# A change to a kernel

A Trainium2 kernel in raw Bass. Each change is traced through the code before it is run; then its result is given, and at the end why.

## The inputs

From the reference program:

~~~python
D_MODEL = 2048
BATCH = 1
SEQ = 256
DEPTH = 1
D_MIX = D_MODEL
HG_DK = 128
HG_DV = 128
HG_WIDTH = D_MIX // 2
HG_HEADS = HG_WIDTH // HG_DV
HG_QK = HG_HEADS * HG_DK
GDN_DK = 128
GDN_DV = 128
GDN_WIDTH = D_MIX - HG_WIDTH
GDN_HEADS = GDN_WIDTH // GDN_DV
GDN_QK = GDN_HEADS * GDN_DK
CONV_K = 4
CHUNK = 64
D_FF = 4 * D_MODEL
N_MOD = 6
EPS = 1e-6
HG_COLS = 2 * HG_QK + 2 * HG_WIDTH
GDN_CONV_CH = 2 * GDN_QK + GDN_WIDTH
GDN_COLS = GDN_CONV_CH + GDN_WIDTH + 2 * GDN_HEADS
IN_COLS = HG_COLS + GDN_COLS
D_CONV = D_MODEL // 2
CONV_WIDTH = 3
N_HEADS = 16
N_KV_HEADS = 4
HEAD_DIM = 64
D_ATTN = N_HEADS * HEAD_DIM
D_KV = N_KV_HEADS * HEAD_DIM
WINDOW = 128
BLOCK = 128
ROPE_THETA = 10000.0
N_BRANCH = 2
D_FF_2 = 5632
SPLIT_SIZES = (D_CONV, D_CONV, D_CONV, D_ATTN, D_KV, D_KV, D_MODEL, D_MODEL)
SPLIT_POINTS = tuple(int(p) for p in np.cumsum(SPLIT_SIZES)[:-1])
D_IN_PROJ = int(sum(SPLIT_SIZES))
_drawn_inputs = setup_inputs
def setup_inputs(seed=0):
    out = dict(first_inputs(seed))
    for name, value in second_inputs(seed + 1).items():
        if name != "x":
            out[name + "_2"] = value
    return out
def setup_inputs(seed=0):
    import zlib
    import numpy as np
    out = dict(_drawn_inputs(seed))
    spreads = {}
    factors = {'post_mix_norm': 2.689,
     'pre_ffn_norm': 2.752,
     'post_ffn_norm': 2.962,
     'hg_norm': 3.445,
     'gdn_norm': 4.327,
     'norm_mix_g_2': 3.163,
     'b_gate_2': 8.0,
     'sink_logits_2': 64.0,
     'norm_ffn_g_2': 15.54,
     'ffn_conv_b_2': 15.13,
     'norm_final_g_2': 7.946}
    for name, (base, spread) in spreads.items():
        noise = np.random.default_rng([zlib.crc32(name.encode()), seed]).standard_normal(out[name].shape)
        drawn = base * np.exp(spread * noise) if base else spread * noise
        out[name] = __import__('jax').numpy.asarray(drawn.astype(out[name].dtype))
    for name, factor in factors.items():
        out[name] = (out[name] * factor).astype(out[name].dtype)
    return out
~~~

## The kernel

This version passes the check below. Parts that the changes do not touch are left out, as marked.

~~~python
from contextlib import ExitStack
import numpy as np
import concourse.bass as bass
from concourse import mybir
F32 = mybir.dt.float32
F32R = mybir.dt.float32r
U32 = mybir.dt.uint32
ALU = mybir.AluOpType
ACT = mybir.ActivationFunctionType
AX = mybir.AxisListType
P = 128
SEQ = 256
NT = SEQ // P
D = 2048
KT = D // P
CH = 512
PK = 2
# ... lines 18 to 23 stand in the diff
EARLY_AT = [(c, 2 * q + j) for q in range(4) for c in range(3) for j in range(2)]
HEADS = 8
GH = 4
GROUPS = HEADS // GH
UN = GH * NT
LEVELS = 7
HALF = P // 2
EPS = 1e-6
LOWEST = -87.0
FF1 = 4 * D
FF2 = 5632
AH, AKV, AD = 16, 4, 64
HG_COLS = 4096
CONV_COLS = 3072
C_ID = 0
C_UP = C_ID + P
# ... lines 40 to 44 left out
ROW_TILES = [
    [("c", KT), ("pre_mix", KT), ("pre_ffn", KT), ("mix2", KT), ("ffn2", KT), ("lb", 2 * HEADS), ("conv_a", 24),
# ... lines 47 to 95 left out
KEPT = {_x[0]: (PAIR_OF[_n], PAIR_OF[:_n + 1].count(PAIR_OF[_n])) for _n, _x in enumerate(CHUNKS)}
def ada_steps():
# ... lines 98 to 104 left out
    assert len(shift) == len(scale) == len(gate) == 2 * KT
# ... lines 106 to 109 left out
GDN_TILES = (["q", "k", "v", "sq", "sk", "grow", "beta", "kk", "qk", "kt", "vt", "p0"]
             + [f"{x}{n}" for n in range(1, LEVELS) for x in ("p", "mod", "xp", "px")
                if (n, x) != (LEVELS - 1, "xp") and (x != "mod" or n == LEVELS - 2)]
# ... lines 113 to 119 left out
TWO_STEPS = sum(_n for _x, _c, _n in SECOND)
TWO_AT, TWO_END, CHUNK_AT = [], {}, {}
for _k, (_x, _c, _n) in enumerate(SECOND):
    TWO_AT += [(_k, _j) for _j in range(_n)]
    TWO_END[len(TWO_AT) - 1] = _k
    CHUNK_AT[(_x, _c)] = _k
# ... lines 126 to 128 left out
TURN_STEP = {_n + 4: SECOND[_k][1] for _n, _k in TWO_END.items() if SECOND[_k][0] == "oo"}
TILE = {}
# ... lines 131 to 139 left out
_number("mod", ["t0", "t1", "t2", "t3"])
_number("gs", ["ab", "abt", "g"])
for _k in range(GROUPS):
    _number(f"gdn{_k}", GDN_TILES)
for _k in range(GROUPS):
    _number(f"hg{_k}", HG_TILES)
# ... lines 146 to 157 left out
def two_blocks(nc, ins, consts, out, probe=None):
    a = ins
    with ExitStack() as ctx:
        def sem(name):
            return ctx.enter_context(nc.semaphore(name))
# ... lines 163 to 170 left out
        early = [at(f"early{n}", [4, CH], 80 + 8 * n if n < 4 else 125 + 8 * n) for n in range(EARLY)]
        early_first = [at(f"early_first{n}", [4, CH], 32 + 8 * (n - 4)) if n >= 4 else early[n] for n in range(EARLY)]
        w_hi = at("w_hi", [RAW, PK, CH], 16, F32R)
        w_lo = at("w_lo", [RAW, PK, CH], 32, F32R)
        op_a = [at("op_a_hi", [KT, SEQ], 48, F32R), at("op_a_lo", [KT, SEQ], 64, F32R)]
        op_b = [[at(f"op_b{n}{x}", [KT // 2, SEQ], 80 + 16 * n + 8 * k, F32R) for k, x in enumerate(("_hi", "_lo"))]
# ... lines 177 to 180 left out
        ones = at("ones", [P], 124.5)
        X = at("X", [NT, D], 125)
        acc = at("acc", [2, D], 141)
# ... lines 184 to 191 left out
        X_T = at("X_T", [KT, SEQ], 173)
# ... lines 193 to 196 left out
        XO = at("XO", [NT, D], 189)
# ... lines 198 to 202 left out
        ab_raw = at("ab_raw", [KT, 16], 194)
        ab_hi = at("ab_hi", [KT, 16], 195, F32R)
        ab_lo = at("ab_lo", [KT, 16], 196, F32R)
# ... lines 206 to 213 left out
        op_c = [at("op_c_hi", [KT, SEQ], 141, F32R), at("op_c_lo", [KT, SEQ], 157, F32R)]
# ... lines 215 to 235 left out
        used = [0]
        def tiny(n):
            used[0] += n
            assert used[0] <= 256
            return small[:, used[0] - n:used[0]]
        c_act, scale_m, shift_m, scale_f, shift_f = (tiny(KT) for _ in range(5))
        lb, one_lb, tmp16 = tiny(HEADS), tiny(HEADS), tiny(KT)
# ... lines 243 to 261 left out
            return bank[:, 2 * n:2 * n + 2, :]
        def side(n):
            if TILE[("mod", 0, "t0")] <= n <= TILE[("gs", 0, "g")]:
                return 0
            return (n + (n >= TILE[("op1", 0, "t0")]) + (n >= TILE[("op3", 0, "t0")])) % 2
        def half(n):
            return bank[:, 6:8, :] if side(n) == 0 else bank[:, 4:6, :]
        def flat(n):
            return half(n).rearrange("p b n -> p (b n)")
        loaded = sem("loaded")
        rows_zeroed = sem("rows_zeroed")
        x_landed = sem("x_landed")
        late = sem("late")
        ab_landed = sem("ab_landed")
        landed = [sem(f"landed{n}") for n in range(RAW)]
        ada_landed = [sem(f"ada_landed{n}") for n in range(2)]
# ... lines 278 to 283 stand in the diff
        taken = [sem(f"pair{n}_taken") for n in range(3)]
        made = sem("made")
        ones_set = sem("ones_set")
        act_step = sem("act_step")
        dve_step = sem("dve_step")
        cols_ready = sem("cols_ready")
        c_floor = sem("c_floor")
        c_exp = sem("c_exp")
        lb_sub = sem("lb_sub")
        lb_exp = sem("lb_exp")
        mod_ready = sem("mod_ready")
        norm_src = sem("norm_src")
        rms_raw = sem("rms_raw")
        xn_ready = sem("xn_ready")
        h32_ready = sem("h32_ready")
        op_hi = sem("op_hi")
# ... lines 300 to 314 left out
                                            "es", "pv")}
        gate = {n: sem("gate_" + n) for n in ("e", "m", "made", "hi", "lo")}
        f2 = {n: sem("f2_" + n) for n in ("made", "cva", "cvg", "e", "h", "hi", "lo", "sum")}
        fin = {n: sem("fin_" + n) for n in ("out", "rest")}
        block = ctx.enter_context(nc.Block())
        class Steps:
            def __init__(self, eng, s):
                self.eng, self.s, self.n = eng, s, 0
            def link(self, ins):
                ins.then_inc(self.s, 1)
                self.n += 1
                self.eng.wait_ge(self.s, self.n)
            def mark(self, ins):
                ins.then_inc(self.s, 1)
                self.n += 1
            def wait(self):
# ... lines 331 to 336 stand in the diff
            raw_landed(act, s, j)
            if isinstance(g, int) and g + gj < RAW:
                pass
            else:
                act.wait_ge(w_used, g + gj - RAW + 1)
            nc.scalar.activation(w_hi[:, gj % RAW], raw[:, j % RAW], ACT.Copy).then_inc(hi_ready, 1)
        def split_lo(dve, g, gj, j):
            dve.wait_ge(hi_ready, g + gj + 1)
            nc.vector.tensor_tensor(w_lo[:, gj % RAW], raw[:, j % RAW], w_hi[:, gj % RAW].bitcast(F32),
                                    ALU.subtract).then_inc(lo_ready, 1)
        def piece(pe, g, gj, hi, lo, kt, where, first, last):
            s = gj % RAW
            pe.wait_ge(hi_ready, g + gj + 1)
            for k in range(PK):
                for t in range(NT):
# ... lines 352 to 355 left out
            for k in range(PK):
                for t in range(NT):
                    mm = nc.tensor.matmul(where[:, t], hi(kt + k, slice(t * P, (t + 1) * P)), w_lo[:, s, k],
                                          start=False, stop=last and k == PK - 1)
            mm.then_inc(w_used, 1)
# ... lines 361 to 369 left out
        def load(sp, s, j, src):
            sp.dma_start(raw[:, j % RAW], src).then_inc(landed[j % RAW], 16)
# ... lines 372 to 380 left out
        KP = KT // PK
# ... lines 382 to 395 left out
        row_src = {
            "c": a["c"][0].rearrange("(r n) -> r n", n=P),
            "pre_mix": a["pre_mix_norm"][0].rearrange("(r n) -> r n", n=P),
            "pre_ffn": a["pre_ffn_norm"][0].rearrange("(r n) -> r n", n=P),
            "mix2": a["norm_mix_g_2"][0].rearrange("(r n) -> r n", n=P),
            "ffn2": a["norm_ffn_g_2"][0].rearrange("(r n) -> r n", n=P),
            "lb": a["hg_lb_logits"].rearrange("a h n -> (a h) n"),
            "conv_a": a["conv_a_w_2"][0].rearrange("k (r n) -> (k r) n", n=P),
            "hg_norm": a["hg_norm"],
            "gdn_norm": a["gdn_norm"],
            "gdn_conv": a["gdn_conv_w"][0].rearrange("k (r n) -> (k r) n", n=P),
            "ffn_conv0": a["ffn_conv_w_2"][0, 0].rearrange("(r n) -> r n", n=P),
            "ffn_conv1": a["ffn_conv_w_2"][0, 1].rearrange("(r n) -> r n", n=P),
            "ffn_conv2": a["ffn_conv_w_2"][0, 2].rearrange("(r n) -> r n", n=P),
            "ffn_bias": a["ffn_conv_b_2"][0].rearrange("(r n) -> r n", n=P),
# ... lines 411 to 417 stand in the diff
            c = ADA_COLS[k // (2 * KT)] + h * 2 * CH
            return w_ada[kt * P:(kt + 1) * P, c:c + 2 * CH]
        def win_piece(n):
            if n < EARLY_STEPS:
                c, k = EARLY_AT[n]
                return w_piece(w_in, PK * k, CHUNKS[c][1])
            if n < GEMM["out"]:
                return w_piece(w_in, PK * (n % KP), CHUNKS[n // KP][1])
            m = n - GEMM["out"]
            return w_piece(w_out, PK * (m % 4) + (KT // 2 if m < 16 else 0), CH * (m // 4 % 4))
        @block.sync
        def _(sp):
            def load_w(name, sn, gn, j, src):
                sp.wait_ge(lo_ready, gn + j - RAW + 1)
                load(sp, sn, j, src)
            sp.dma_start(table[:], consts).then_inc(loaded, 16)
            sp.wait_ge(rows_zeroed, 1)
            for r, tile in enumerate(ROW_TILES):
                k = 0
                for name, n in tile:
                    sp.dma_start(rows[k:k + n, r], row_src[name]).then_inc(loaded, 16)
                    k += n
            sp.dma_start(a_log, bcast(a["gdn_a_log"][0], HEADS)).then_inc(loaded, 16)
            sp.dma_start(dt_b, bcast(a["gdn_dt_bias"][0], HEADS)).then_inc(loaded, 16)
            sp.dma_start(sink, bcast(a["sink_logits_2"][0], AH)).then_inc(loaded, 16)
            sp.dma_start(X[:], x_in).then_inc(x_landed, 16)
            sp.dma_start(ab_raw[:], w_in[:, HG_COLS + 4096:HG_COLS + 4112].rearrange("(k p) n -> p k n", p=P)) \
                .then_inc(ab_landed, 16)
# ... lines 446 to 452 stand in the diff
                sp.dma_start(early_at(n)[:], w_ada[4 * P * r:4 * P * (r + 1), c0:c0 + CH].rearrange("(k p) n -> p k n", p=P)) \
                    .then_inc(early_landed[n % EARLY], 16)
            def load_in(n):
                if n >= RAW:
                    sp.wait_ge(lo_ready, n - RAW + 1)
                load(sp, 0, n, win_piece(n))
            for n in range(32):
                load_early(n)
                for m in EARLY_LOADS.get(n, ()):
                    load_in(m)
            def load_ada(k, dst):
                sp.wait_ge(ada_used, ADA_BASE + k - 1)
                sp.dma_start(dst[:, k % 2], ada_piece(k)).then_inc(ada_landed[k % 2], 16)
            for n in range(EARLY_DONE - RAW, STEPS):
                if n + RAW < STEPS:
# ... lines 468 to 470 left out
                if n == GEMM["out"]:
                    sp.wait_ge(w_used, GEMM["out"])
                    sp.dma_start(X0[:], x_in).then_inc(x_landed, 16)
                if n == HG_FIRST + GROUPS * HG_STAGES + 2:
                    sp.wait_ge(hg["lo"], GROUPS)
                    sp.dma_start(gate_rows[:, 0], bcast(a["b_ada"][0, 2 * D:3 * D], D)).then_inc(late, 16)
                    sp.dma_start(gate_rows[:, 1], bcast(a["post_mix_norm"][0], D)).then_inc(late, 16)
# ... lines 478 to 480 left out
            sp.wait_ge(norm_src, NT)
            sp.dma_start(gate_rows_f[:, 0], bcast(a["b_ada"][0, 5 * D:6 * D], D)).then_inc(late, 16)
            sp.dma_start(gate_rows_f[:, 1], bcast(a["post_ffn_norm"][0], D)).then_inc(late, 16)
            a0 = 3 * 2 * KT
            for k in range(a0, a0 + 2):
                load_ada(k, ada_raw_f)
            def ffn_loads(i):
                si = s - 8 + 16 * i
                for k in range(KP):
                    load_w("ffn", si, si, k, w_piece(w_ff1, PK * k, CH * i))
                    if k in (4, 5):
                        h = k - 4
                        sp.wait_ge(ada_used, ADA_BASE + a0 + 2 * i + h - 1)
                        r = w_ada[i * P:(i + 1) * P, :] if isinstance(i, int) else w_ada[bass.ds(i * P, P), :]
                        sp.dma_start(ada_raw_f[:, h], r[:, 5 * D + 2 * CH * h:5 * D + 2 * CH * (h + 1)]) \
# ... lines 496 to 499 left out
            with sp.Fori(1, FF1 // CH) as i:
# ... lines 501 to 505 left out
            def gate_bias(n):
                b = a["b_gate_2"][0]
                for x in range(2):
                    sp.dma_start(gbias[n % 2][:, x], bcast(b[D * x + CH * n:D * x + CH * (n + 1)], CH)).then_inc(late, 16)
            for n in range(TWO_STEPS):
                load_w("two", g, g, n, two_piece(n))
                if n == CONV_STEP - 2:
                    sp.wait_ge(att["lo"], 2)
                    gate_bias(0)
                    gate_bias(1)
                for m in (2, 3):
                    if n == 8 * CHUNK_AT[("zb", 1)] + 8 + 24 * (m - 2) + 6:
                        sp.wait_ge(taken[CHUNK_AT[("zb", m - 2)] % 2], two_uses(CHUNK_AT[("zb", m - 2)]) + 1)
# ... lines 519 to 523 left out
            with sp.Fori(1, FF2 // CH) as i:
# ... lines 525 to 531 left out
            sp.dma_start(fin_norm[:], bcast(a["norm_final_g_2"], D)).then_inc(late, 16)
# ... lines 533 to 535 left out
            for h in range(2):
                for t, s in ((0, fin["out"]), (1, fin["rest"])):
                    part = slice(D // 2 * h, D // 2 * (h + 1))
                    sp.wait_ge(s, h + 1)
                    sp.dma_start(o_out[:, t, part], XO[:, t, part]).then_inc(stored, 16)
            sp.wait_ge(stored, 16 * 2 * NT)
        @block.tensor
        def _(pe):
            reader = [None, None]
            def tile_free(n):
                if reader[side(n)] is not None:
                    pe.wait_ge(*reader[side(n)])
            def tile_done(mm, n, s, value):
                mm.then_inc(made, 1)
                reader[side(n)] = (s, value)
            def units(n, fn, s, value, count=UN):
                tile_free(n)
                for u in range(count):
                    mm = fn(u, flat(n)[:, u * P:(u + 1) * P])
                tile_done(mm, n, s, value)
            def turned(o, src):
                return nc.tensor.transpose(o, src, ident)
            def mul(o, l, r):
                return nc.tensor.matmul(o, l, r, start=True, stop=True)
            pe.wait_ge(loaded, N_LOADED)
            n = TILE[("rows", 0, "rows")]
            units(n, lambda u, o: turned(o, rows[:, u]), cols_ready, 1, 7)
            def column_sums(n, src, done):
                tile_free(n)
# ... lines 565 to 577 stand in the diff
                n = TILE[("op0", 0, f"t{q}")]
# ... lines 579 to 584 stand in the diff
                units(n, lambda u, o: turned(o, XN[:, u % NT, (4 * q + u // NT) * P:(4 * q + u // NT + 1) * P]),
                      h32_ready, 4 + q + 1)
            def turn_rows(k, q):
                n = TILE[(f"op{k}", 0, f"t{q}")]
                units(n, lambda u, o: turned(o, X[:, u % NT, (4 * q + u // NT) * P:(4 * q + u // NT + 1) * P]),
                      op_lo, 4 * k + q + 1)
            def first_chunk(g, where, k):
                if k == 3:
                    pe.wait_ge(op_lo, 15)
                for j in range(KP):
                    if k == 1 and j == 1:
                        turn_normed(3)
                    if k == 3 and j == 2:
                        pe.wait_ge(taken[SECOND_LAST % 2], two_uses(SECOND_LAST) + 1)
                        turn_rows(3, 3)
                    pe.wait_ge(op_lo, 4 * k + j // 2 + 1)
# ... lines 601 to 603 left out
            QF, KF, VF, E, GM, MT, QK, CT, X_, XT, PP, VB, KG, QD = gd_t
# ... lines 605 to 609 left out
            def decay_stages():
# ... lines 611 to 614 left out
                tile_free(n)
                for kt in range(KT):
# ... lines 617 to 619 left out
                    mm = nc.tensor.matmul(o, ab_lo[:, kt], op_a[0][:, kt], start=False, stop=kt == KT - 1)
                tile_done(mm, n, gd["abt"], 1)
# ... lines 622 to 624 left out
                tile_free(n)
                for t in range(NT):
                    mm = nc.tensor.transpose(flat(n)[:, t * 16:(t + 1) * 16], abt[0:16, t * P:(t + 1) * P], ident[0:16, 0:16])
                tile_done(mm, n, gd["ab"], 1)
# ... lines 629 to 634 left out
                tile_free(n)
                for t in range(NT):
                    mm = mul(flat(n)[:, t * HEADS:(t + 1) * HEADS], upper, log_a[:, t])
                tile_done(mm, n, gd["g"], 1)
                yield
                yield
            def gdn_stages(g):
# ... lines 642 to 651 left out
                def square_sums(x):
                    W("sq", x + 1, 2)
                    n, src = T(("sq", "sk")[x]), [CT, X_][x]
                    tile_free(n)
                    for b in range(2):
                        mm = mul(half(n)[:, b], ones[:], src[:, 4 * b:4 * b + 4].rearrange("p u n -> p (u n)"))
                    tile_done(mm, n, gd["lnp"], 2 * g + x + 1)
# ... lines 659 to 674 left out
                units(T("kk"), lambda u, o: mul(o, KF[:, u], QD[:, u]), gd["kk"], g + 1)
                units(T("qk"), lambda u, o: mul(o, KF[:, u], QF[:, u]), gd["qk"], g + 1)
# ... lines 677 to 685 left out
                for lev in range(1, LEVELS - 1):
# ... lines 687 to 689 left out
                    units(T(f"p{lev}"), lambda u, o: mul(o, ct[:, u], X_[:, u]), gd["p"], (LEVELS - 1) * g + lev)
                    if lev == LEVELS - 2:
                        pe.wait_ge(ada_used, ADA_BASE + 2 * KT * (g + 1))
# ... lines 693 to 695 left out
                    units(T(f"xp{lev}"), lambda u, o: mul(o, XT[:, u], PP[:, u]), gd["xx"], (LEVELS - 2) * g + lev)
                    units(T(f"px{lev}"), lambda u, o: mul(o, PP[:, u], XT[:, u]), gd["x"], LEVELS * g + lev + 1)
# ... lines 698 to 701 left out
                units(T(f"p{lev}"), lambda u, o: mul(o[HALF:, :HALF], CT[:HALF, u, HALF:], X_[:HALF, u, :HALF]),
# ... lines 703 to 705 left out
                units(T(f"px{lev}"), lambda u, o: mul(o[:HALF, HALF:], PP[HALF:, u, :HALF], XT[HALF:, u, HALF:]),
# ... lines 707 to 710 left out
                units(T("u"), lambda u, o: mul(o, XT[:, u], VB[:, u]), gd["u"], g + 1)
                W("kg")
                units(T("wt"), lambda j, o: mul(o, KG[:, j], XT[:, NT * j + 1]), gd["wt"], g + 1, GH)
                yield
                W("u")
                units(T("s1"), lambda j, o: mul(o, KG[:, GH + j], PP[:, NT * j]), gd["s1"], g + 1, GH)
# ... lines 717 to 719 left out
                units(T("ws"), lambda j, o: mul(o, E[:, j], E[:, GH + j]), gd["vn"], g + 1, GH)
# ... lines 721 to 724 left out
                def gd_out(u, o):
                    j, t = u // NT, u % NT
                    mm = nc.tensor.matmul(o, QK[:, u], PP[:, u], start=True, stop=t == 0)
                    if t == 1:
                        mm = nc.tensor.matmul(o, QD[:, j], E[:, GH + j], start=False, stop=True)
                    return mm
# ... lines 731 to 736 left out
            def hg_stages(g):
# ... lines 738 to 744 left out
                for lev in range(LEVELS):
                    pe.wait_ge(hg["qe"], LEVELS * g + lev + 1)
                    pe.wait_ge(hg["ke"], LEVELS * g + lev + 1)
                    if lev < LEVELS - 1:
                        units(T(f"lev{lev}"), lambda u, o: mul(o, KE[lev % 2][:, u], QE[lev % 2][:, u]),
                              hg["pred"], (LEVELS + 1) * g + lev + 1)
                    else:
                        units(T(f"lev{lev}"), lambda u, o: mul(o[:HALF, HALF:], KE0[:, u, :HALF], QE0[:, u, HALF:]),
                              hg["pred"], (LEVELS + 1) * g + lev + 1)
                    yield
                units(T("diag"), lambda u, o: mul(o, K[:, u], Q[:, u]), hg["pred"], (LEVELS + 1) * (g + 1))
# ... lines 756 to 762 left out
                units(T("s1"), lambda j, o: mul(o, KE0[:, GH + j], i_in(NT * j)), hg["s1"], g + 1, GH)
# ... lines 764 to 767 left out
                def hg_out(u, o):
                    j, t = u // NT, u % NT
                    mm = nc.tensor.matmul(o, A[:, u], i_in(u), start=True, stop=t == 0)
                    if t == 1:
                        mm = nc.tensor.matmul(o, QE0[:, j], QE0[:, GH + j], start=False, stop=True)
                    return mm
# ... lines 774 to 779 left out
            def gate_sums(name, q, src, ada, done, halves=(0, 1)):
                pe.wait_ge(ada_used, ada)
                for h in halves:
                    n = TILE[(name, 0, q + str(h))]
                    tile_free(n)
                    for b in range(2):
                        mm = mul(half(n)[:, b], ones[:], src[:, (2 * h + b) * CH:(2 * h + b + 1) * CH])
                    tile_done(mm, n, gt_ready, done + h)
            def stages():
                for _ in range(FIRST - 9):
                    yield
                yield from decay_stages()
                yield
                yield
                for g in range(GROUPS):
                    yield from gdn_stages(g)
                for g in range(GROUPS):
                    yield from hg_stages(g)
                for _ in range(GT_STEP - HG_FIRST - GROUPS * HG_STAGES):
                    yield
                gate_sums("gt", "m", acc_w, ADA_BASE + 6 * KT, 1)
            stage = stages()
            hi, lo = of(op_a)
            for n in range(STEPS):
                if n < EARLY_STEPS:
# ... lines 805 to 814 stand in the diff
                    c, k = n // KP, n % KP
                    if k == 0:
                        pe.wait_ge(taken[c % 2], PAIR_OF[:c].count(c % 2))
                    piece(pe, 0, n, hi, lo, PK * k, pair(c % 2), k == 0, k == KP - 1)
                else:
                    c, k = (n - GEMM["out"]) // 4, n % 4
                    if k == 0:
                        pe.wait_ge(taken[c % 2], USES["out"][c % 2] + c // 2)
                    if k == 0 and c % 4 == 0:
                        s = gd if c < 4 else hg
                        pe.wait_ge(s["hi"], GROUPS)
                        pe.wait_ge(s["lo"], GROUPS)
                    piece(pe, 0, n, *of_b(8 if c < 4 else 0), PK * k, pair(c % 2), k == 0, k == 3)
                next(stage, None)
            next(stage, None)
            for q in range(3):
                turn_normed(q)
            u_ff = USES["ffn"]
            def turn_block(src, s):
                for kt in range(4):
                    for t in range(NT):
                        mm = turned(flat(0)[:, kt * SEQ + t * P:kt * SEQ + (t + 1) * P], src[:, t, kt * P:(kt + 1) * P])
                mm.then_inc(s, 1)
            def up(i, g):
                pe.wait_ge(taken[2], u_ff[2] + i - 1)
                chunk(pe, g, 0, of(op_a), KT, pair(2))
# ... lines 841 to 869 left out
            gate_sums("gt2", "f", acc_f, ADA_BASE + 8 * KT, 3, (0,))
            down(FF1 // CH - 1, g0 + 248, 0, begin=lambda: gate_sums("gt2", "f", acc_f, ADA_BASE + 8 * KT, 3, (1,)))
# ... lines 872 to 875 left out
            def attention_stages():
# ... lines 877 to 887 left out
                for b in range(8):
                    kv, t = b // 2, b % 2
                    n = TILE[("att", 0, f"sc{b}")]
                    tile_free(n)
                    for par in range(2):
                        part = slice(AD * par, AD * par + AD)
                        for x in range(2):
                            pr = 2 * kv + x
                            mm = mul(half(n)[:, par, x * SEQ:(x + 1) * SEQ], QTs[pr // 4][part, NT * (pr % 4) + t],
                                     KTs[part, NT * kv:NT * kv + NT].rearrange("p t n -> p (t n)"))
                    tile_done(mm, n, att["s"], b + 1)
# ... lines 899 to 905 left out
                    tile_free(n)
                    for u in range(4):
                        for kb in range(2):
                            v = proj2[:, kb, 8 * CH + 256 + kv * AD:8 * CH + 256 + (kv + 1) * AD]
                            mm = nc.tensor.matmul(flat(n)[:, u * AD:(u + 1) * AD], PT[b % 2][:, 2 * u + kb], v,
                                                  start=kb == 0, stop=kb == 1)
                    tile_done(mm, n, att["pv"], b + 1)
# ... lines 913 to 972 left out
            def up2(i, g, turn=None):
# ... lines 974 to 976 left out
                else:
                    chunk(pe, g, 0, of(op_a), KT, pair(2))
# ... lines 979 to 1017 left out
        def _(act):
# ... lines 1019 to 1037 left out
            def rms(src, junk, *waits):
# ... lines 1039 to 1042 left out
                st.link(f(r_a, sq_sum, ACT.Ln, scale=1.0 / D, bias=eps))
# ... lines 1044 to 1054 left out
            def squares(src, c, into):
                part = slice(CH * c, CH * (c + 1))
                if squared[0]:
                    act.wait_ge(sq_part, squared[0])
                st.link(f(into[:, 0:CH], src[:, 0, part], ACT.Square, accum_out=parts[:, 0, c:c + 1]))
                f(into[:, 0:CH], src[:, 1, part], ACT.Square, sq_part, accum_out=parts[:, 1, c:c + 1])
                squared[0] += 1
            def root(n):
                act.wait_ge(sq_ready, n)
                st.link(f(r_a, sq_sum, ACT.Ln, scale=1.0 / D, bias=eps))
# ... lines 1065 to 1076 left out
            for q in range(4):
                n = TILE[("op0", 0, f"t{q}")]
                take(n)
                f(X_T[:, 4 * q:4 * q + 4].rearrange("p k n -> p (k n)"), flat(n), ACT.Copy, xt_ready)
# ... lines 1081 to 1084 left out
            def finish_heads(s, g, T, squares, sq, dst):
# ... lines 1086 to 1089 left out
                st.link(f(hrstd, hsum, ACT.Ln, scale=1.0 / P, bias=eps))
# ... lines 1091 to 1098 left out
            QF, KF, VF, E, GM, MT, QK, CT, X_, XT, PP, VB, KG, QD = gd_t
# ... lines 1100 to 1102 left out
            def decay_stages():
# ... lines 1104 to 1116 left out
                f(gs_t2, gs_t2, ACT.Ln, gd["lz"], bias=ones[:, 0:1])
# ... lines 1118 to 1123 left out
            def gdn_stages(g):
# ... lines 1125 to 1142 left out
                def inverse_norm(x, name, e):
                    take(T(name))
                    f(tile(e), flat(T(name)), ACT.Ln, gd["lnp"], bias=eps)
# ... lines 1146 to 1299 left out
            st.link(f(r_a, sq_sum, ACT.Ln, scale=1.0 / D, bias=eps))
# ... lines 1301 to 1348 left out
            def attention_stages():
# ... lines 1350 to 1359 left out
                for b in range(8):
                    yield
                    act.wait_ge(att["mx"], b + 1)
                    for x in range(4):
                        sc = S[b % 2][:, 2 * x:2 * x + 2].rearrange("p u n -> p (u n)")
                        ins = f(sc, sc, ACT.Exp, bias=k_nm[:, 4 * (b % 2) + x:4 * (b % 2) + x + 1],
# ... lines 1366 to 1482 left out
            for h in range(2):
                part = XO[:, 1, D // 2 * h:D // 2 * (h + 1)]
                f(part, part, ACT.Copy, fin["rest"], scale=r_n[:, 1:2])
        @block.vector
        def _(dve):
# ... lines 1488 to 1495 left out
            def tt(out_, x, y, op, s=None):
                ins = v.tensor_tensor(out_, x, y, op)
                return ins if s is None else ins.then_inc(s, 1)
            def sigmoid_tail(t):
                st.link(v.tensor_scalar(t, t, 1.0, None, ALU.add))
                st.link(v.reciprocal(t, t))
            v.memset(eps, EPS)
            v.memset(ones[:], 1.0).then_inc(ones_set, 1)
# ... lines 1504 to 1511 left out
            st.link(tt(c_act, col("c"), tmp16, ALU.mult))
            dve.wait_ge(lb_exp, 2)
            st.link(tt(one_lb, lb, one_lb, ALU.add))
            st.link(v.reciprocal(one_lb, one_lb))
            st.link(tt(lb, lb, one_lb, ALU.mult))
            st.link(v.tensor_scalar(one_lb, lb, -1.0, 1.0, ALU.mult, ALU.add))
            def add_ada(kt, src, dst, first=False):
                if first:
                    v.tensor_scalar(dst, src, kt, None, ALU.mult).then_inc(ada_used, 1)
                else:
                    v.scalar_tensor_tensor(out=dst, in0=src, scalar=kt, in1=dst, op0=ALU.mult, op1=ALU.add).then_inc(ada_used, 1)
            def add_woven_ada(k):
                kt, h = k % (2 * KT) // 2, k % 2
                dve.wait_ge(ada_landed[h], 16 * (k // 2) + 16)
                if kt:
                    dve.wait_ge(ada_used, ADA_BASE + k - 1)
                add_ada(c_act[:, kt:kt + 1], ada_raw[:, h], acc_w[:, 2 * CH * h:2 * CH * (h + 1)], kt == 0)
            def newton(k, r=None, done=None):
                if not k:
                    dve.wait_ge(rms_raw, 1)
                st.link(v.tensor_scalar(r_ms, sq_sum, 1.0 / D, EPS, ALU.mult, ALU.add))
# ... lines 1533 to 1535 left out
                st.link(v.tensor_scalar(r_b, r_b, -0.5, 1.5, ALU.mult, ALU.add))
# ... lines 1537 to 1541 left out
            def gather(n):
                dve.wait_ge(sq_part, 4 * n)
                v.tensor_reduce(sq_sum, parts, AX.X, ALU.add).then_inc(sq_ready, 1)
# ... lines 1545 to 1559 left out
            def operand(name, k, r, scale, shift):
                dve.wait_ge(rms_raw, r + 1)
                newton(r)
                def normed(q):
                    part = slice(CH * q, CH * (q + 1))
                    for t in range(NT):
                        ins = v.tensor_scalar(XN[:, t, part], X[:, t, part], r_n[:, t:t + 1], None, ALU.mult)
                    ins.then_inc(xn_ready, 1)
                def modulated(q):
# ... lines 1569 to 1572 left out
                    for kt in range(4):
                        x = 4 * q + kt
                        src = flat(n)[:, kt * SEQ:(kt + 1) * SEQ]
                        ins = v.tensor_scalar(H32[:, q % 2, kt], src, scale[:, x:x + 1], shift[:, x:x + 1],
                                              ALU.mult, ALU.add)
# ... lines 1578 to 1586 left out
                modulated(2)
                for j in (4, 5):
                    split_lo(dve, GEMM["ffn"], j, j)
                low_rows(k, 2, H32[:, 0])
                modulated(3)
                for j in (6, 7):
                    split_lo(dve, GEMM["ffn"], j, j)
                low_rows(k, 3, H32[:, 1])
            bias = col("b_ada")
            def add_shift(n, c0, shift, b0, s):
                tt(shift, flat(n)[:, c0:c0 + KT], bias[:, b0:b0 + KT], ALU.add, s)
            def add_scale(n, c0, scale, b0, gain, done):
                tt(scale, flat(n)[:, c0:c0 + KT], bias[:, b0:b0 + KT], ALU.add, mod_ready)
                dve.wait_ge(mod_ready, done)
                st.link(v.scalar_tensor_tensor(out=scale, in0=scale, scalar=1.0, in1=gain, op0=ALU.add, op1=ALU.mult))
            def add_early(n):
# ... lines 1603 to 1621 stand in the diff
                dve.wait_ge(xt_ready, q + 1)
                for kt in range(4 * q, 4 * q + 4):
                    ins = v.tensor_scalar(X_T[:, kt], X_T[:, kt], scale_m[:, kt:kt + 1], shift_m[:, kt:kt + 1],
                                          ALU.mult, ALU.add)
                ins.then_inc(h32_ready, 1)
            def early_low(q):
                low_rows(0, q, X_T[:, 4 * q:4 * q + 4])
            def early_split(*pieces):
                for n in pieces:
                    split_lo(dve, 0, n, n)
            newton(0)
# ... lines 1633 to 1638 stand in the diff
            early_low(0)
            add_early(5)
            early_split(4, 5)
            add_early(6)
            early_split(6)
            add_early(7)
            early_split(7)
            add_early(8)
            early_operand(1)
            add_early(9)
            early_low(1)
            early_split(8, 9)
            add_early(10)
            early_split(10, 11)
            add_early(11)
# ... lines 1654 to 1667 left out
            def finish_heads(name, s, g, T, squares, sq, res, dst):
                dve.wait_ge(s[sq], g + 1)
                v.tensor_reduce(hsum, squares[:], AX.X, ALU.add).then_inc(s["ss"], 1)
# ... lines 1671 to 1686 left out
            QF, KF, VF, E, GM, MT, QK, CT, X_, XT, PP, VB, KG, QD = gd_t
            def blocks(t, lev):
                return tile(t).rearrange("p (b n) -> p b n", n=2 << lev)
            def hg_stages(g):
# ... lines 1691 to 1699 left out
                for j in range(GH):
                    h = g * GH + j
                    ins = v.tensor_scalar(D1[:, NT * j:NT * j + NT], D0[:, NT * j:NT * j + NT], one_lb[:, h:h + 1],
                                          lb[:, h:h + 1], ALU.mult, ALU.add)
                ins.then_inc(hg["f"], 1)
                dve.wait_ge(hg["f"], g + 1)
                st.link(v.tensor_scalar(K[:], D1[:], -1.0, 1.0, ALU.mult, ALU.add))
                yield
                dve.wait_ge(hg["lf"], g + 1)
                for u in range(UN):
                    ins = v.tensor_tensor_scan(B[:, u], ones[:], D0[:, u], 0.0, ALU.mult, ALU.add)
# ... lines 1711 to 1766 left out
            def decay_stages():
# ... lines 1768 to 1774 left out
                st.link(tt(gs_t1, ab[:, :, 0:HEADS], dt_b.unsqueeze(1).to_broadcast(per_head), ALU.add))
# ... lines 1776 to 1782 left out
                st.link(v.scalar_tensor_tensor(out=gs_t1, in0=gs_t1, scalar=0.0, in1=gs_t2, op0=ALU.max, op1=ALU.add))
# ... lines 1784 to 1793 left out
            def add_modulation(g):
                n = TILE[(f"gdn{g}", 0, "mod5")]
                take(n)
                if g == 0:
                    add_shift(n, 0, shift_f, 3 * KT, mod_ready)
                else:
                    add_scale(n, 0, scale_f, 4 * KT, col("pre_ffn"), 6)
            def gdn_stages(g):
# ... lines 1802 to 1815 left out
                for x, (name, c) in enumerate((("q", QF), ("k", KF), ("v", VF))):
                    W("tap", x + 1, 3)
                    src, dst = flat(T(name)).rearrange("p (j n) -> p j n", j=GH), tile(c).rearrange("p (j n) -> p j n", j=GH)
                    for tap in (2, 1, 0):
                        back = 3 - tap
                        for j in range(GH):
                            w = taps[:, 24 * tap + HEADS * x + g * GH + j:24 * tap + HEADS * x + g * GH + j + 1]
                            ins = v.scalar_tensor_tensor(out=dst[:, j, back:], in0=src[:, j, :SEQ - back], scalar=w,
                                                         in1=dst[:, j, back:], op0=ALU.mult, op1=ALU.add)
# ... lines 1825 to 1906 left out
            def gate_row(name, q, dst, rows_, landed_late):
                dve.wait_ge(late, landed_late)
                for h in range(2):
                    n = TILE[(name, 0, q + str(h))]
                    take(n)
                    part = slice(1024 * h, 1024 * (h + 1))
                    tt(dst[:, part], flat(n), rows_[:, 0, part], ALU.add, gt_ready)
                    dve.wait_ge(gt_ready, (1 if q == "m" else 3) + h)
                    st.link(tt(dst[:, part], dst[:, part], rows_[:, 1, part], ALU.mult))
                    yield
            def times_gate(src, c, gate_):
                d = src[:, :, CH * c:CH * (c + 1)]
                st.mark(tt(d, d, gate_[:, CH * c:CH * (c + 1)].unsqueeze(1).to_broadcast([P, NT, CH]), ALU.mult))
# ... lines 1920 to 1932 left out
            def add_out(c):
# ... lines 1934 to 1936 left out
                tt(d, d, pair(c % 2), ALU.add, taken[c % 2])
# ... lines 1938 to 1956 left out
            for t in range(NT):
                v.scalar_tensor_tensor(out=X[:, t], in0=Y1[:, t], scalar=r_n[:, t:t + 1], in1=X0[:, t],
                                       op0=ALU.mult, op1=ALU.add).then_inc(norm_src, 1)
# ... lines 1960 to 1967 left out
            def add_down(dst, i, c, g):
                x = (c + 1) % 2
                dve.wait_ge(w_used, g)
                tt(dst[:, :, CH * c:CH * (c + 1)], dst[:, :, CH * c:CH * (c + 1)], pair(x), ALU.add, taken[x])
# ... lines 1972 to 1977 left out
            def add_ffn_ada(kt, h, first=False):
                a0 = 6 * KT
                dve.wait_ge(ada_landed[h], 16 * (a0 // 2 + kt) + 16)
                if not first:
                    dve.wait_ge(ada_used, ADA_BASE + a0 + 2 * kt + h - 1)
                add_ada(c_act[:, kt:kt + 1] if isinstance(kt, int) else c_act[:, bass.ds(kt, 1)], ada_raw_f[:, h],
# ... lines 1984 to 2016 left out
            def residual_quarter(q):
                part = slice(CH * q, CH * (q + 1))
                for t in range(NT):
                    ins = v.scalar_tensor_tensor(out=X[:, t, part], in0=Y[:, t, part], scalar=r_n[:, t:t + 1], in1=X[:, t, part],
                                                 op0=ALU.mult, op1=ALU.add)
# ... lines 2022 to 2037 left out
            def rotate(t, src, heads, outs, s=None):
# ... lines 2039 to 2050 left out
                for o in outs:
                    ins = tt(o[:, :, 32:64], t1, t2, ALU.add)
# ... lines 2053 to 2056 left out
            def soft(b):
# ... lines 2058 to 2062 left out
                v.scalar_tensor_tensor(out=sc, in0=flat(n).rearrange("p (u n) -> p u n", n=SEQ), scalar=AD ** -0.5, in1=mask,
                                       op0=ALU.mult, op1=ALU.add).then_inc(att["s"], 1)
# ... lines 2065 to 2073 left out
            def weigh(b):
                kv, t, o = b // 2, b % 2, 4 * (b % 2)
                dve.wait_ge(att["es"], b + 1)
                st.link(tt(k_rd[:, o:o + 4], k_sum[:, o:o + 4], k_es[:, o:o + 4], ALU.add))
# ... lines 2078 to 2085 left out
            def attention_stages():
# ... lines 2087 to 2108 left out
                for x in range(2):
                    dve.wait_ge(att["hi"], 1 + x)
                    part = [op_b[1][y][:, 4 * x:4 * x + 4].rearrange("p k n -> p (k n)") for y in range(2)]
                    tt(part[1], flat(TILE[("att", 0, f"at{x}")]), part[0].bitcast(F32), ALU.subtract, att["lo"])
                    yield
            def conv_stages():
                taps_a = col("conv_a")
                for g in range(2):
# ... lines 2117 to 2124 left out
                    for j in range(4):
                        ins = v.scalar_tensor_tensor(out=dst[:, j, 1:], in0=src[:, j, :SEQ - 1], scalar=w(0, j), in1=dst[:, j, 1:],
                                                     op0=ALU.mult, op1=ALU.add)
                    st.link(ins)
                    for j in range(4):
                        ins = v.scalar_tensor_tensor(out=dst[:, j, :SEQ - 1], in0=src[:, j, 1:], scalar=w(2, j),
                                                     in1=dst[:, j, :SEQ - 1], op0=ALU.mult, op1=ALU.add)
# ... lines 2132 to 2139 left out
                    part = [op_b[0][x][:, 4 * g:4 * g + 4].rearrange("p k n -> p (k n)") for x in range(2)]
                    tt(part[1], tile(M), part[0].bitcast(F32), ALU.subtract, att["lo"])
# ... lines 2142 to 2149 left out
            def gate_in(k, x, n):
# ... lines 2151 to 2154 left out
                for t in range(NT):
                    ins = v.scalar_tensor_tensor(out=z_t[n % 2][y][:, t], in0=pair(k % 2)[:, t], scalar=r_two[:, t:t + 1],
                                                 in1=gbias[n % 2][:, y], op0=ALU.mult, op1=ALU.add)
# ... lines 2158 to 2168 left out
            def add_mix(k, n):
                d = X[:, :, CH * n:CH * (n + 1)]
                tt(d, d, pair(k % 2), ALU.add, taken[k % 2])
# ... lines 2172 to 2206 left out
            def conv_up(i, k, dst, s):
# ... lines 2208 to 2212 left out
                for j in range(4):
                    ins = v.tensor_scalar(dst[:, j], src[:, j], at_(taps_f[1], j), at_(bias_f, j), ALU.mult, ALU.add)
                ins.then_inc(f2["sum"], 1)
                dve.wait_ge(f2["sum"], 4 * i + 2 * k + 1)
                for j in range(4):
                    ins = v.scalar_tensor_tensor(out=dst[:, j, 1:], in0=src[:, j, :SEQ - 1], scalar=at_(taps_f[0], j),
                                                 in1=dst[:, j, 1:], op0=ALU.mult, op1=ALU.add)
                ins.then_inc(f2["sum"], 1)
                dve.wait_ge(f2["sum"], 4 * i + 2 * k + 2)
                for j in range(4):
                    ins = v.scalar_tensor_tensor(out=dst[:, j, :SEQ - 1], in0=src[:, j, 1:], scalar=at_(taps_f[2], j),
                                                 in1=dst[:, j, :SEQ - 1], op0=ALU.mult, op1=ALU.add)
# ... lines 2225 to 2247 left out
            def times_final(c):
                part = slice(CH * c, CH * (c + 1))
                dve.wait_ge(taken[(c + 1) % 2], _u[(c + 1) % 2] - 1 + c // 2)
                st.mark(tt(XO[:, :, part], X[:, :, part], fin_norm[:, part].unsqueeze(1).to_broadcast([P, NT, CH]), ALU.mult))
# ... lines 2252 to 2267 left out
            for h in range(2):
                part = XO[:, 0, D // 2 * h:D // 2 * (h + 1)]
                v.tensor_scalar(part, part, r_n[:, 0:1], None, ALU.mult).then_inc(fin["out"], 1)
        @block.gpsimd
        def _(pool):
# ... lines 2273 to 2282 left out
            for n in range(4):
                k = CHUNK_AT[("oo", n)]
                pool.wait_ge(taken[k % 2], two_uses(k) + 1)
                p.tensor_tensor(ma[:, 0], ma[:, 0], ma[:, 1], ALU.add).then_inc(gate["m"], 1)
# ... lines 2287 to 2305 left out
~~~

## The check

Each version is built for the chip and then run in the instruction-level simulator with its race detector on. The run must end, and the outputs must be finite and agree with the reference within bounds. A version can fail by a data race, a semaphore race, a deadlock, NaN or inf, wrong values, a read of memory that it has not written, or a refusal by the build. The simulator fills memory that was never written with NaN and refuses most reads of bytes that still belong to an earlier tile. The race detector takes semaphore waits and drains, with what follows from them, as order. Queue order serves between TensorE's matmuls and transposes, except in the row-tile case below; on another engine it does not order a compute instruction's write after an earlier compute instruction's read, whatever the distance. It also counts as data races, when nothing orders them, two engines on one PSUM bank and 32-partition quadrant, reads included; two matmuls from different row tiles of one tiling mode into one bank and quadrant; and two Pool instructions in which different Q7 cores both read or both write the same 16 partitions, the cores being counted from each operand's start partition. A wait on an engine's compute instruction covers its earlier compute instructions. Most reads of SBUF or PSUM bytes last written under another tensor's name are refused, padding included.

## Change 1, to the kernel above

~~~diff
--- before.py
+++ after.py
@@ -18,6 +18,8 @@
 RAW = 4
 EARLY = 6
 EARLY_STEPS = 24
+EARLY_PE = [(3,), (2, 3)]
+EARLY_DVE = [[_k for _k in range(4) if _k not in _x] for _x in EARLY_PE]
 EARLY_LOADS = {7: range(0, 4), 11: range(4, 8), 17: (8, 9), 19: (10, 11), 21: (12, 13), 25: (14, 15), 27: (16, 17), 29: (18, 19)}
 EARLY_DONE = 20
 EARLY_SPLITS = [range(0, 4), range(4, 9), range(9, 15), range(15, EARLY_DONE + 1)]
@@ -278,6 +280,7 @@
         early_landed = [sem(f"early_landed{n}") for n in range(EARLY)]
         xt_ready = sem("xt_ready")
         ada_used = sem("ada_used")
+        early_used = sem("early_used")
         hi_ready = sem("hi_ready")
         lo_ready = sem("lo_ready")
         w_used = sem("w_used")
@@ -331,6 +334,8 @@
                 self.eng.wait_ge(self.s, self.n)
         def raw_landed(eng, s, j):
             eng.wait_ge(landed[j % RAW], 4 * (s + j - j % RAW) + 16)
+        def early_sums_done(pairs):
+            return 2 * sum(len(EARLY_DVE[p % 2]) for p in range(pairs))
         def early_at(n):
             return early[n % EARLY] if n >= EARLY else early_first[n]
         def split_hi(act, s, j, g, gj):
@@ -411,7 +416,7 @@
             "b_ada": a["b_ada"][0].rearrange("(r n) -> r n", n=P),
         }
         N_LOADED = 16 * (1 + len(row_src) + 3)
-        ADA_BASE = 8 * KT
+        ADA_BASE = 2 * 2 * sum(len(x) for x in EARLY_DVE) * 4
         ADA_COLS = [3 * D, 4 * D, 2 * D, 5 * D]
         def ada_piece(k):
             kt, h = k % (2 * KT) // 2, k % 2
@@ -446,7 +451,8 @@
             def load_early(n):
                 q, r, x = n // 8, n % 8 // 2, n % 2
                 if n >= EARLY:
-                    sp.wait_ge(ada_used, 4 * (n - EARLY + 2 - n % 2))
+                    sp.wait_ge(ada_used, early_sums_done((n - EARLY) // 2 + 1))
+                    sp.wait_ge(early_used, (n - EARLY) // 2 + 1)
                 c0 = D * x + CH * q
                 if n == EARLY + 4:
                     sp.wait_ge(xt_ready, 4)
@@ -565,13 +571,31 @@
                 for j in range(KT):
                     mm = mul(flat(n)[:, j:j + 1], src[:, j * P:(j + 1) * P], ones[:, 0:1])
                 tile_done(mm, n, mod_ready, done)
+            def early_column(q, x, j):
+                n = TILE[("mod", 0, f"t{q}")]
+                c = CH * (q % 2) + 4 * x + j
+                return flat(n)[:, c:c + 1]
+            def early_turn(q, r):
+                if r == 0:
+                    pe.wait_ge(*((mod_ready, q - 1) if q >= 2 else (xt_ready, 4)))
+                m = 4 * q + r
+                for x in range(2):
+                    pe.wait_ge(early_landed[(2 * m + x) % EARLY], 16 * ((2 * m + x) // EARLY) + 16)
+                for x in range(2):
+                    src = early_at(2 * m + x)
+                    for k in EARLY_PE[m % 2]:
+                        kt = 4 * r + k
+                        for j in range(4):
+                            mm = nc.tensor.matmul(early_column(q, x, j), src[:, k, j * P:(j + 1) * P], c_act[:, kt:kt + 1],
+                                                  start=r == 0 and k == EARLY_PE[0][0] and x == 0 and j == 0, stop=False)
+                mm.then_inc(early_used, 1)
             def early_sums(q):
-                pe.wait_ge(ada_used, 32 * (q + 1))
+                pe.wait_ge(ada_used, early_sums_done(4 * (q + 1)))
                 n = TILE[("mod", 0, f"t{q}")]
-                tile_free(n)
                 for x in range(2):
                     for j in range(4):
-                        mm = mul(flat(n)[:, 4 * x + j:4 * x + j + 1], acc[:, x, (4 * q + j) * P:(4 * q + j + 1) * P], ones[:, 0:1])
+                        mm = nc.tensor.matmul(early_column(q, x, j), acc[:, x, (4 * q + j) * P:(4 * q + j + 1) * P], ones[:, 0:1],
+                                              start=False, stop=x == 1 and j == 3)
                 tile_done(mm, n, mod_ready, q + 1)
             pe.wait_ge(xn_ready, 2)
             for q in range(4):
@@ -579,6 +603,8 @@
                 units(n, lambda u, o: turned(o, XN[:, u % NT, (4 * q + u // NT) * P:(4 * q + u // NT + 1) * P]),
                       xt_ready, q + 1)
             pe.wait_ge(ones_set, 1)
+            for r in range(4):
+                early_turn(0, r)
             def turn_normed(q):
                 pe.wait_ge(xn_ready, 3 + q)
                 n = TILE[("op1", 0, f"t{q}")]
@@ -805,10 +831,14 @@
                     c, k = EARLY_AT[n]
                     if n % 6 == 0:
                         early_sums(n // 6)
+                        if n < 18:
+                            early_turn(n // 6 + 1, 0)
                         pe.wait_ge(op_lo, n // 6 + 1)
                     if n == 4:
                         pe.wait_ge(xt_ready, 4)
                     piece(pe, 0, n, hi, lo, PK * k, pair(c), k == 0, k == KP - 1)
+                    if n % 6 >= 3 and n < 18:
+                        early_turn(n // 6 + 1, n % 6 - 2)
                     if n == EARLY_STEPS - 1:
                         reader[1] = (taken[2], 1)
                 elif n < GEMM["out"]:
@@ -1603,19 +1633,22 @@
                 q, r = n // 4, n % 4
                 for x in range(2):
                     dve.wait_ge(early_landed[(2 * n + x) % EARLY], 16 * ((2 * n + x) // EARLY) + 16)
-                for k in range(4):
+                used = early_sums_done(n)
+                for k in EARLY_DVE[n % 2]:
                     kt = 4 * r + k
                     for x in range(2):
                         dst, src = acc[:, x, CH * q:CH * (q + 1)], early_at(2 * n + x)[:, k]
                         if kt:
-                            dve.wait_ge(ada_used, 8 * n + 2 * k + x - 1)
+                            dve.wait_ge(ada_used, used - 1)
                         add_ada(c_act[:, kt:kt + 1], src, dst, kt == 0)
+                        used += 1
             def early_operand(q):
                 n = TILE[("mod", 0, f"t{q}")]
                 take(n)
                 part = slice(4 * q, 4 * q + 4)
-                st.mark(tt(shift_m[:, part], flat(n)[:, 0:4], bias[:, part], ALU.add))
-                tt(scale_m[:, part], flat(n)[:, 4:8], bias[:, KT + 4 * q:KT + 4 * q + 4], ALU.add, mod_ready)
+                c = CH * (q % 2)
+                st.mark(tt(shift_m[:, part], flat(n)[:, c:c + 4], bias[:, part], ALU.add))
+                tt(scale_m[:, part], flat(n)[:, c + 4:c + 8], bias[:, KT + 4 * q:KT + 4 * q + 4], ALU.add, mod_ready)
                 dve.wait_ge(mod_ready, q + 1)
                 st.link(v.scalar_tensor_tensor(out=scale_m[:, part], in0=scale_m[:, part], scalar=1.0,
                                                in1=col("pre_mix")[:, part], op0=ALU.add, op1=ALU.mult))
@@ -1633,6 +1666,7 @@
             scaled_rows()
             for n in range(4):
                 add_early(n)
+            dve.wait_ge(early_used, 3)
             early_split(0, 1, 2, 3)
             early_operand(0)
             add_early(4)
~~~

### Trace

1. The hunks, in order.
- Constants: `EARLY_PE = [(3,), (2, 3)]`, so `EARLY_DVE = [[0,1,2],[0,1]]`.
- New semaphore `early_used`.
- `early_sums_done(pairs)` counts `ada_used` increments.
- `ADA_BASE` changes from 128 to a sum over `EARLY_DVE`.
- SP: `load_early` waits on `ada_used` and `early_used`.
- PE: new `early_column` and `early_turn`. `early_sums` accumulates in PSUM banks 6 and 7 and loses `tile_free`.
- PE: `early_turn(0, 0..3)` after the XN transposes; the other turns sit between pieces.
- DVE: `add_early` covers fewer k. `early_operand` reads columns at `CH * (q % 2)`. A wait for `early_used` 3 precedes the first split.

2. Counts. `early_sums_done` gives 0, 6, 10, 16, 20 for 0 to 4 pairs, and 40, 60, 80 for 8, 12 and 16. `ADA_BASE` = 2·2·5·4 = 80, equal to all sixteen pairs. In `add_early`, `used` starts at the previous total. The preceding write to the same x slice is two increments back, so `used - 1` covers it. At n=1 the first wait is 5, and increment 5 is x=0 of k=2 in pair 0. At n=15 `used` starts at 76 and ends at 80. kt=0 is in `EARLY_DVE[0]`, so the overwriting first write still occurs for each q. This closes.

3. Split of the sum. Does each kt count once? Even m: DVE has k 0,1,2 and PE has 3. Odd m: DVE has 0,1 and PE has 2,3. With r = m%4, kt = 4r+k. The stationary `src[:, k, j*P:(j+1)*P]` has contraction rows kt·128+p and 128 output columns; the moving operand is `c_act[:, kt:kt+1]`. The result is the same dot product that `acc` against `ones` gives, in the same orientation. Operands are fp32 in SBUF and the output is fp32 [128,1] in PSUM, all legal.

4. PSUM bits. `side` is 0 for the mod tiles, so `half` is banks 6 and 7. Column 512·(q%2)+4x+j puts even q in bank 6 and odd q in bank 7. `start` is true when r=0, k=3, x=0, j=0; at r=0, m is even, so k is only 3 and exactly one matmul of the group has it. The Trainium skill's PSUM page says such a matmul clears the written bits of the whole bank over the quadrants it writes, and that a later one without the flag overwrites where the bit is clear and adds where set. So columns 1 to 7 overwrite on first touch, later turns add, and `early_sums` adds the `acc` part with start=False. All outputs cover 128 partitions, so no quadrant is partly named. Does another start land in the same bank inside a group? Pieces use `pair(0..2)`, banks 0 to 5. `early_turn(1, 0)` starts in bank 7 after `early_sums(0)` finished with bank 6. Tiles numbered after t3 cannot precede `early_sums(3)`, since `take` depends on the order of `made`. None is found.

5. Removed `tile_free`. For q=0 and 1 the previous readers of banks 6 and 7 are the op0 copies by ACT, ordered by `xt_ready` 4. For q=2 the wait is `mod_ready` 1, given by the second read in `early_operand(0)`; a wait on it covers the earlier shift read. For q=3 it is `mod_ready` 2. While DVE reads bank q%2, PE writes only the other bank until that wait. After t3, `tile_done` leaves `(mod_ready, 4)` for the next side-0 tile. No bank conflict follows.

6. Buffer reuse by SP. Load n replaces load n−6 of pair (n−6)//2. For n=6: `ada_used` 6 and `early_used` 1. For n=13: 20 and 4. For n=31: pair 12, so `ada_used` `early_sums_done(13)` = 66 and `early_used` 13. The turns run in pair order m=0..15: (0,0..3); (1,0) at step 0; (1,1..3) after steps 3,4,5; and likewise to step 17. The last matmul of each turn increments. PE reads of both x buffers are covered. The `early_landed` semaphore cannot receive the next DMA's counts before PE and DVE have passed their waits for the earlier one.

7. Overlap with `w_lo`. Loads 4 and 5 sit at 32 and 40 KiB, inside `w_lo` (32 to 48). PE reads them in `early_turn(0, 2)`, the third turn. `dve.wait_ge(early_used, 3)` stands before `early_split(0, 1, 2, 3)`. DVE's own reads of pair 2 end at increment 16, and the last `add_early(3)` instruction waits for 18. Closed.

8. `c_act` for PE. It is written through `st.link` before `newton(0)` and `scaled_rows()`; PE waits for `xn_ready` 2. The inside of `scaled_rows` is left out, but it is a DVE helper, and `normed` makes the increments from the third on. Also `xt_ready` 4 follows the XN transposes. The read is ordered.

9. Can the new waits form a cycle? DVE `add_early(m)` needs loads 2m and 2m+1, which need turn m−3.
- m=3: turn 0 needs only loads 0,1 and `xt_ready`.
- DVE's wait for `early_used` 3 needs loads up to 5.
- `early_sums(0)` needs `ada_used` 20, already given before `early_operand(0)`.
- m=7: turn 4 is (1,0), before `op_lo` 1 is waited.
- m=8: turn 5 follows piece 3, which needs `lo_ready` 4, already split.
- m=9: turn 6 follows piece 4, needing split 4, done before `add_early(6)`.
- m=10: turn 7 follows piece 5, split already.
- m=11: turn 8 is (2,0), after `early_sums(1)` (`ada_used` 40) and `mod_ready` 1, before `op_lo` 2 is waited.

10. The later half. m=12: turn 9 follows piece 9, which needs split 9, made before `add_early(10)`. m=13 and 14 need pieces 10 and 11, split before `add_early(11)`. m=15 needs turn 12, (3,0), with `ada_used` 60 and `mod_ready` 2, before `op_lo` 3. Turn (3,3) needs loads 30,31, which ask for `lo_ready` 16 through the earlier `load_in(19)`; SP had that requirement already. The DVE order from line 1654 on is left out, but each new dependence for m=12..15 rests on work already shown. No cycle.

11. Later reuse of the early buffers. PE now reads 80 to 96 KiB as late as step 17. Printed overlapping names are `op_b` at 80 and `op_c` at 141; both hold later operands, made from results PE issues after step 18. The addresses of `ada_raw` and the GDN tiles are left out. If `ada_raw` overlapped, `load_ada(0)` would wait only for `ada_used` 79, which says nothing of PE. The printed lines show no such overlap.

12. Weighing. Counts, flags, bank alternation and the waits agree. The riskiest new access is PE's read of loads 4 and 5 inside `w_lo`, closed by `dve.wait_ge(early_used, 3)`; next is the restart of bank 6 at q=2, closed by the `mod_ready` wait. What remains open is an unseen address or literal count. The forecast is a pass.

Verdict before the run: it passes the check (chance of passing: 85 in 100).

### Result

The version passed the check.

## Why change 1 passed

A near version failed with a data race:

~~~text
RaceCondition: Single-core race (core 0)
WRITE(w_lo_59) without proper synchronization with prior op READ(early_first4_56) which is PE instruction #64, but this WRITE is only synchronized with PE instructions through #47.
Prior Instruction I-1743 :  PE Matmult wait:S[early_landed5]>=16 out=[dt.float32@bank_set+3072:[[4096, 128], [1, 1]]] in=[dt.float32@small_68_set+11:[[256, 128], [1, 1]], dt.float32@early_first4_56_set+1536:[[2048, 128], [1, 128]]] start_tensor_calc=False stop_tensor_calc=False tile_size=(128, 128) tile_position=(0, 0) 
[cut]
~~~

From that version to this one:

~~~diff
--- before.py
+++ after.py
@@ -1667,4 +1667,5 @@
             for n in range(4):
                 add_early(n)
+            dve.wait_ge(early_used, 3)
             early_split(0, 1, 2, 3)
             early_operand(0)
~~~

The version holds because each new PE read of an early buffer is ordered before the bytes are reused. The tightest place is pair 2. `early_first` puts load 4 at 32 KiB and load 5 at 40, inside `w_lo` (32 to 48), and `early_turn(0, 2)` now reads both on TensorE. DVE's first `split_lo` calls write `w_lo`, so `dve.wait_ge(early_used, 3)` must precede them.

The near version lacked that line. Its message names a write of `w_lo_59` against PE instruction #64, a read of `early_first4_56` at +1536, which is k=3, j=0. The count fits: 7 row transposes, 32 of XN, 8 matmuls of turn 0 reach #47; turn 1 adds 16, so turn 2 starts at #64. Order through #47 is `early_used` 1, which SP had waited for at load 6. The write is likely piece 1, since `w_lo` slot 1 covers 36 to 40 KiB and k=3 of load 4 lies at 38 to 40.

The rule, from the check and the message: another engine's read must be ordered before the overwrite by a semaphore. Elsewhere `early_used` in `load_early` guards reloads, and the `mod_ready` wait guards bank reuse. By the Trainium skill's PSUM page, one start per q clears the bank's bits, so later columns overwrite and then add.

On a chip. No chip run of this version is shown, and a pass in the simulator leaves that open.

The trace in hindsight. The forecast was right. Step 7 decided it: it found loads 4 and 5 inside `w_lo` and closed them with the line whose absence made the near version fail.

Step 6 is false in "Load n replaces load n−6": loads 4 and 5 lie in `early_first` at 32 and 40 KiB, while loads 10 and 11 go to `early[4]` and `early[5]` at 157 and 165. What overwrites loads 4 and 5 is `w_lo`.

Step 11 goes too far in saying that `ada_used` 79 "says nothing of PE": that increment belongs to pair 15, whose loads 30 and 31 SP issued after `early_used` 13. It leaves only turns 13 to 15 uncovered.

Step 4's claim that no tile numbered after t3 comes before `early_sums(3)`, step 8's reading of `scaled_rows`, step 10's DVE order from line 1654 and step 11's unseen addresses rested on left-out lines. The pass settles these doubts for the simulator only.

To carry over. When a read of a staging buffer moves to another engine, list every tensor placed over those bytes, not only the next load into the same slot, and check that each writer is ordered after the new read, by a wait on the new reader's semaphore or by another wait that covers that read.
